# A change to a kernel

A Trainium2 kernel in raw Bass. Each change is traced through the code before it is run; then its result is given, and at the end why.

## The inputs

From the reference program:

~~~python
D_MODEL = 1024
BATCH = 1
SEQ = 256
DEPTH = 2
HEAD_DIM = 64
N_MIXERS = 4
GROUP_HEADS = D_MODEL // HEAD_DIM // N_MIXERS
GROUP_WIDTH = GROUP_HEADS * HEAD_DIM
MIX_WIDTH = N_MIXERS * GROUP_WIDTH
MLA_Q_RANK = 256
MLA_KV_RANK = 128
MLA_NOPE = 64
MLA_ROPE = 32
MLA_V = HEAD_DIM
DIL_CONFIGS = ((128, 1), (512, 4), (2048, 16))
DIFF_QK = HEAD_DIM // 2
DIFF_V = HEAD_DIM
D_FF_DENSE = 2816
N_EXPERTS = 8
TOP_K = 2
D_FF_EXPERT = 3584
N_DENSE = (DEPTH + 1) // 2
N_MOE = DEPTH // 2
ROPE_THETA = 10000.0
NORM_EPS = 1e-6
BLOCK = 128
NEG_INF = -1e30
IN_SIZES = (MLA_Q_RANK, MLA_KV_RANK, MLA_ROPE,
            GROUP_WIDTH, GROUP_WIDTH, GROUP_WIDTH,
            GROUP_WIDTH, GROUP_WIDTH, GROUP_WIDTH, GROUP_HEADS,
            GROUP_WIDTH, GROUP_WIDTH, GROUP_WIDTH)
IN_WIDTH = 2724
kernel_name = 'hybrid_parallel_group_decoder'
_drawn_inputs = setup_inputs
def setup_inputs(seed: int = 0) -> dict:
    key = jax.random.key(seed)
    ks = jax.random.split(key, 24)
    gain = lambda k, shape: 1.0 + _normal(k, shape, 0.01)
    return {
        'x': _normal(ks[0], (BATCH, SEQ, D_MODEL), 1.0),
        'g_mix': gain(ks[1], (DEPTH, D_MODEL)),
        'w_in': _normal(ks[2], (DEPTH, D_MODEL, IN_WIDTH), D_MODEL ** -0.5),
        'b_forget': _normal(ks[3], (DEPTH, GROUP_HEADS), 0.1),
        'g_q_lat': gain(ks[4], (DEPTH, MLA_Q_RANK)),
        'g_kv_lat': gain(ks[5], (DEPTH, MLA_KV_RANK)),
        'w_uq': _normal(ks[6], (DEPTH, MLA_Q_RANK, GROUP_HEADS * (MLA_NOPE + MLA_ROPE)), MLA_Q_RANK ** -0.5),
        'w_ukv': _normal(ks[7], (DEPTH, MLA_KV_RANK, GROUP_HEADS * (MLA_NOPE + MLA_V)), MLA_KV_RANK ** -0.5),
        'lambda_q1': _normal(ks[8], (DEPTH, DIFF_QK), 0.1),
        'lambda_k1': _normal(ks[9], (DEPTH, DIFF_QK), 0.1),
        'lambda_q2': _normal(ks[10], (DEPTH, DIFF_QK), 0.1),
        'lambda_k2': _normal(ks[11], (DEPTH, DIFF_QK), 0.1),
        'g_diff_sub': gain(ks[12], (DEPTH, DIFF_V)),
        'w_out': _normal(ks[13], (DEPTH, MIX_WIDTH, D_MODEL), MIX_WIDTH ** -0.5),
        'g_ffn': gain(ks[14], (DEPTH, D_MODEL)),
        'w_ffn_gate': _normal(ks[15], (N_DENSE, D_MODEL, D_FF_DENSE), D_MODEL ** -0.5),
        'w_ffn_up': _normal(ks[16], (N_DENSE, D_MODEL, D_FF_DENSE), D_MODEL ** -0.5),
        'w_ffn_down': _normal(ks[17], (N_DENSE, D_FF_DENSE, D_MODEL), D_FF_DENSE ** -0.5),
        'w_router': _normal(ks[18], (N_MOE, D_MODEL, N_EXPERTS), D_MODEL ** -0.5),
        'w_exp_gate': _normal(ks[19], (N_MOE, N_EXPERTS, D_MODEL, D_FF_EXPERT), D_MODEL ** -0.5),
        'w_exp_up': _normal(ks[20], (N_MOE, N_EXPERTS, D_MODEL, D_FF_EXPERT), D_MODEL ** -0.5),
        'w_exp_down': _normal(ks[21], (N_MOE, N_EXPERTS, D_FF_EXPERT, D_MODEL), D_FF_EXPERT ** -0.5),
        'g_final': gain(ks[22], (D_MODEL,)),
    }
def setup_inputs(seed=0):
    import zlib
    import numpy as np
    out = dict(_drawn_inputs(seed))
    spreads = {}
    factors = {'g_mix': 3.965,
     'g_q_lat': 8.0,
     'g_kv_lat': 8.0,
     'g_diff_sub': 16.034,
     'g_final': 31.929,
     'g_ffn': 5.279}
    for name, (base, spread) in spreads.items():
        noise = np.random.default_rng([zlib.crc32(name.encode()), seed]).standard_normal(out[name].shape)
        drawn = base * np.exp(spread * noise) if base else spread * noise
        out[name] = jnp.asarray(drawn.astype(out[name].dtype))
    for name, factor in factors.items():
        out[name] = (out[name] * factor).astype(out[name].dtype)
    return out
~~~

## The kernel

This version passes the check below. Parts that the changes do not touch are left out, as marked.

~~~python
import math
from contextlib import ExitStack
import concourse.bass as bass
import numpy as np
from concourse import mybir
F32 = mybir.dt.float32
F32R = mybir.dt.float32r
I32 = mybir.dt.int32
U32 = mybir.dt.uint32
ALU = mybir.AluOpType
ACT = mybir.ActivationFunctionType
AX = mybir.AxisListType
P = 128
D_MODEL, SEQ, DEPTH = 1024, 256, 2
TILES = SEQ // P
KC = D_MODEL // P
HEADS, HEAD_DIM = 4, 64
GROUP = HEADS * HEAD_DIM
Q_RANK, KV_RANK, NOPE, ROT = 256, 128, 64, 32
QK_A = NOPE + ROT
DIFF_QK = 32
IN_WIDTH = 2724
D_FF, D_FF_EXPERT, EXPERTS = 2816, 3584, 8
EPS = 1e-6
NEG = -1e30
DIL_CONFIGS = ((128, 1), (512, 4), (2048, 16))
AUG = HEAD_DIM + 2
CQ, CKV, KR = 0, 256, 384
QB, KB_, VB = 416, 672, 928
QCOL, KCOL, VCOL, FCOL = 1184, 1440, 1696, 1952
QD, KD, VD = 1956, 2212, 2468
# ... lines 32 to 38 stand in the diff
EX_STEPS = D_FF_EXPERT // FW
EX_CHUNKS = 3 * EX_STEPS
assert EX_CHUNKS % RING == 0
SLOTS = 96
ROUNDS = -(-SEQ // SLOTS)
ITEMS = EXPERTS * ROUNDS
# ... lines 45 to 82 left out
MIX_UNITS = 4 * NZ + len(W_UNITS)
# ... lines 84 to 109 left out
def _constants():
# ... lines 111 to 113 left out
    parts = [
# ... lines 115 to 138 left out
def plan_chunks(w):
    chunks = []
    def rows(src):
# ... lines 142 to 181 left out
EX_UNITS = 4 * EX_CHUNKS
# ... lines 183 to 186 left out
EX_BASE = M1_BASE + MIX_UNITS
# ... lines 188 to 193 left out
LAST_ITEM = EXPERTS - 1
EX_POS = {c: i for i, c in enumerate(ff_order(EX_STEPS))}
# ... lines 196 to 227 left out
def build(nc, w, out):
# ... lines 229 to 242 left out
    with ExitStack() as ctx:
        def sb(name, shape, dt=F32):
            return ctx.enter_context(nc.sbuf_tensor(name, shape, dt))
        def sem(name):
            return ctx.enter_context(nc.semaphore(name))
        ps = ctx.enter_context(nc.psum_tensor("ps", [P, 8, 512], F32))
# ... lines 249 to 254 left out
        g_sub = sb("g_sub", [P, DEPTH])
        b_f = sb("b_f", [P, DEPTH, HEADS])
        lam_in = sb("lam_in", [P, 4, DEPTH, DIFF_QK])
        lam_s = sb("lam_s", [P, 2, DEPTH])
        lam_junk = sb("lam_junk", [P, DIFF_QK])
        neg_lam = sb("neg_lam", [P, DEPTH])
        w_r = sb("w_r", [P, KC, EXPERTS])
        g_row = sb("g_row", [P, D_MODEL])
# ... lines 263 to 268 stand in the diff
        row_sum = sb("row_sum", [P, NJ, 8])
        row_inv = sb("row_inv", [P, NJ, 8])
        lat_ss = sb("lat_ss", [P, TILES, 2])
# ... lines 272 to 277 left out
        top_i = sb("top_i", [P, TILES, 8], U32)
        top_f = sb("top_f", [P, TILES, 8])
        route = sb("route", [P, 4, TILES])
# ... lines 281 to 287 stand in the diff
        x = sb("x", [P, TILES, D_MODEL])
        hn = sb("hn", [P, TILES, D_MODEL])
        y = hn
        hT = sb("hT", [P, KC, SEQ])
# ... lines 292 to 309 left out
        last_acts = sb("last_acts", [P, 2, FW], F32R)
# ... lines 311 to 318 left out
        sel = sb("sel", [P, TILES, P])
        back_id = sb("back_id", [P, 1 + TILES])
        xgT_cols = [hTs[:, :, :, :].rearrange("p i c n -> p (i c n)")[:, b * 2 * KC * P:(b + 1) * 2 * KC * P].rearrange(
            "p (i c n) -> p i c n", i=2, c=KC) for b in range(2)]
        xgTs = [cols[:, :, :, 0:SLOTS] for cols in xgT_cols]
        def ff_rows(s, i):
            return acts[:, i, :] if s < FF_STEPS - 1 else last_acts[:, i, :]
        actT_cols = [acts[:, :, b * FW:(b + 1) * FW].rearrange("p i (q n) -> p i q n", q=4) for b in range(2)]
        ex_actTs = [cols[:, :, :, 0:SLOTS] for cols in actT_cols]
        ex_act = [ff_act[0:SLOTS, b * FW:(b + 1) * FW] for b in range(2)]
# ... lines 329 to 334 stand in the diff
        def cst(name):
            a, n = CONST[name]
            return const[:, a:a + n]
        ident, tri, ones = cst("ident"), cst("tri"), cst("ones")
# ... lines 339 to 352 left out
        x_done = sem("x_done")
        x_half = [sem(f"x_half_{l}") for l in range(DEPTH)]
        dve_c, act_c, pool_c = sem("dve_c"), sem("act_c"), sem("pool_c")
        lam_sum, lam_exp = sem("lam_sum"), sem("lam_exp")
        def per_layer(name):
            return [sem(f"{name}_{l}") for l in range(DEPTH)]
# ... lines 359 to 391 left out
        unit_done = sem("unit_done")
# ... lines 393 to 403 left out
        grow_in = sem("grow_in")
# ... lines 405 to 409 left out
        meta_in = sem("meta_in")
# ... lines 411 to 421 left out
        eo_done = sem("eo_done")
        scattered = sem("scattered")
        back_done = sem("back_done")
# ... lines 425 to 430 stand in the diff
            a = GAIN_AT["g_ffn" if n % 2 else "g_mix"] + (n // 2) * KC
            return g_cols[:, a:a + KC]
        def bc(ap, axis, shape):
# ... lines 434 to 466 left out
        def xcols(h):
            return slice(h * 512, (h + 1) * 512)
        def gate_of(i):
            r, e = divmod(i, EXPERTS)
            return meta[0:SLOTS, r, e, 2:3].bitcast(F32)
        def scatters_before(i):
            return i if i <= LAST_ITEM else i - 1
# ... lines 474 to 478 left out
        def _(sp):
            def slot_free(n):
# ... lines 481 to 483 left out
                if k >= RING_A and not any(m >= (FF_AT if l == 0 else EX_AT) for m in before):
                    sp.wait_ge(y_done[l], NJ)
# ... lines 486 to 505 left out
            for dst, src in first:
                sp.dma_start(dst, src).then_inc(first_in, 16)
            (_, shape, _, src), = chunks[0]
            for u in range(4):
                sp.dma_start(slot_view(0, 0, shape)[:, 2 * u:2 * u + 2, :], src[:, 2 * u:2 * u + 2, :]).then_inc(z0_in[u], 16)
# ... lines 511 to 521 left out
            for dst, src in rest:
                sp.dma_start(dst, src).then_inc(rest_in, 16)
            sp.dma_start(const[:, head:], w["const"][:, head:]).then_inc(const_in, 16)
# ... lines 525 to 533 left out
            for dst, src in small:
                sp.dma_start(dst, src).then_inc(small_in, 16)
# ... lines 536 to 541 left out
            def expert_chunk(i, e, c):
# ... lines 543 to 545 left out
                sp.wait_ge(lo_done, i * EX_UNITS + (EX_BASE + 4 * (c - RING + 1)))
                kind, s = ff_order(EX_STEPS)[c % EX_CHUNKS]
                if kind == "d":
                    dst = slot_view(n, 0, (4, D_MODEL))
                    src = down_w[:, bass.ds(e * FQ + 4 * s, 4), :]
                else:
                    dst = slot_view(n, 0, (KC, FW))
                    src = (gate_w if kind == "g" else up_w)[:, bass.ds(e * KC, KC), s * FW:(s + 1) * FW]
                sp.dma_start(dst, src).then_inc(slot_in[chunk_slot(n)], 16)
            def expert_items(first):
                with sp.Fori(first, first + EXPERTS - 1) as i:
                    for c in range(1, EX_CHUNKS):
                        expert_chunk(i, i - first, c)
                    expert_chunk(i, i - first + 1, EX_CHUNKS)
                last = first + EXPERTS - 1
# ... lines 561 to 569 stand in the diff
            count = sp.value_load(most_i[0:1, 0:1], min_val=0, max_val=SEQ)
            with sp.If(count > SLOTS):
# ... lines 572 to 580 stand in the diff
            def link(ins):
                links[0] += 1
                ins.then_inc(pool_c, 1)
                pool.wait_ge(pool_c, links[0])
            def rsqrt_mean(dst, src, n, width, signal):
                link(pool.tensor_scalar(dst, src, 1.0 / n, EPS, ALU.mult, ALU.add))
                pool.tensor_tensor(dst, dst, half_neg[:, 0:width], ALU.pow).then_inc(signal, 1)
            def norm(n):
                for t in range(TILES):
                    pool.wait_ge(sq_done, TILES * n + t + 1)
                    rsqrt_mean(rstd[:, n, t:t + 1], sumsq[:, n, t:t + 1], D_MODEL, 1, rstd_done)
            def rope_b_tile(l, t):
# ... lines 593 to 600 left out
                pool.tensor_tensor(v, a, b, ALU.add).then_inc(rope_b[l], 1)
            def mixer(l):
# ... lines 603 to 607 left out
                pool.tensor_tensor(flat, flat, half_neg[:, 0:4], ALU.pow).then_inc(lat_rs[l], 1)
# ... lines 609 to 616 left out
                for t in range(TILES):
                    pool.wait_ge(z_done[l], 2 * 4 + t + 1)
                    q = z[:, t, QCOL:QCOL + GROUP].rearrange("p (h d) -> p h d", h=HEADS)
                    pool.tensor_scalar(qC[:, t, :, 0:HEAD_DIM], q, HEAD_DIM ** -0.5, None,
                                       ALU.mult).then_inc(augq_done[l], 1)
            def token_rows():
                for t in range(TILES):
                    pool.wait_ge(hn_done, 2 * t + 2)
                    pool.dma_start(hn_d[t * P:(t + 1) * P, :], hn[:, t, :]).then_inc(hn_out, 16)
                pool.dma_start(g_row[:, :], w["g_final"].partition_broadcast(P)).then_inc(grow_in, 16)
            def slot_table():
                pool.wait_ge(slots_done, 1)
                pool.wait_ge(empty_out, 16 * ROUNDS)
# ... lines 630 to 634 left out
                for r in range(ROUNDS):
                    pool.dma_start(meta[0:SLOTS, r, :, :].rearrange("p e k -> p (e k)"),
                                   slots_d.rearrange("(r p e) k -> r p (e k)", r=ROUNDS, p=SLOTS)[r]).then_inc(meta_in, 16)
                pool.wait_ge(meta_in, 16 * ROUNDS)
            def gather(i):
                r, e = divmod(i, EXPERTS)
                pool.wait_ge(xg_ps, i)
                pool.indirect_dma_start(xg, None, hn_d, bass.IndirectOffsetOnAxis(ap=meta[0:SLOTS, r, e, 0:1], axis=0),
# ... lines 643 to 649 stand in the diff
            def reload():
# ... lines 651 to 668 stand in the diff
                norm(2 * l + 1)
                if l == 0:
                    pool.dma_start(g_row[:, :], w["g_ffn"][1].partition_broadcast(P)).then_inc(grow_in, 16)
                    pool.wait_ge(empty_done, 1)
                    for r in range(ROUNDS):
                        pool.dma_start(slots_d.rearrange("(r p e) k -> r p (e k)", r=ROUNDS, p=SLOTS)[r],
                                       empty_i[0:SLOTS, :]).then_inc(empty_out, 16)
            token_rows()
            pool.memset(acts[:, :, :].rearrange("p i (q n) -> p (i q) n", n=P)[:, :, SLOTS:P].bitcast(F32), 0.0).then_inc(unused_clear, 1)
            slot_table()
            pool.wait_ge(hn_out, 16 * TILES)
            for i in range(LAST_ITEM):
                gather(i + 1)
                if i == 0:
# ... lines 683 to 689 stand in the diff
                more_rounds()
        @block.scalar
        def _(act):
            links = [0]
            def link(ins):
                links[0] += 1
                ins.then_inc(act_c, 1)
                act.wait_ge(act_c, links[0])
            def squares(n, t):
                act.activation(hn[:, t, :], x[:, t, :], ACT.Square, accum_out=sumsq[:, n, t:t + 1]).then_inc(sq_done, 1)
            def norm_squares(l, t):
                n = 2 * l + 1
                act.wait_ge(x_done, 2 * (n - 1) + t + 1)
# ... lines 703 to 707 left out
            def mixer_high(l, j):
# ... lines 709 to 714 left out
                if v >= UNITS:
                    act.wait_ge(unit_done, v + 1 - UNITS)
                act.activation(as_block(ex_unit(v, 2 * wid)[0], 2), src, ACT.Copy).then_inc(hi_done, 1)
            def mixer(l):
                def z_chunk(c, t):
# ... lines 720 to 722 left out
                    else:
                        act.wait_ge(unit_done, mixer_unit(l, 4 * c + 3) + 1)
# ... lines 725 to 729 left out
                    if c == NZ - 1:
                        act.activation(kC[:, t, :, 0:HEAD_DIM], as_block(ps[:, t, 0:GROUP], HEADS), ACT.Copy,
                                       scale=rms).then_inc(aug_done[l], 1)
                        a += GROUP
                    first = Z_COLS[c][0]
                    act.activation(z[:, t, a:b], ps[:, t, a - first:b - first], ACT.Copy,
                                   scale=rms).then_inc(z_done[l], 1)
                def exps(k):
                    act.wait_ge(max_done[l], k + 1)
                    _, _, n, _, nk = JOBS[k]
                    for s in range(n):
                        e = E[:, k % 2, s * nk:(s + 1) * nk]
                        ins = act.activation(e, e, ACT.Exp, bias=neg_max[:, k, s:s + 1],
                                             accum_out=row_sum[:, k, s:s + 1])
# ... lines 744 to 819 left out
            def dense_chunk(kind, s, first=0, last=4):
# ... lines 821 to 823 left out
                for v, src in ff_parts(kind, s)[first:last]:
                    if v >= UNITS:
                        act.wait_ge(unit_done, v + 1 - UNITS)
                    dst = ex_unit(v, src.shape[1] * src.shape[2])[0]
                    act.activation(as_block(dst, src.shape[1]), src, ACT.Copy).then_inc(hi_done, 1)
            def expert_chunk(i, c, first=0, last=4):
# ... lines 830 to 832 left out
                for u in range(first, last):
                    v = EX_BASE + 4 * c + u
                    act.wait_ge(unit_done, i * EX_UNITS + (v + 1 - UNITS))
                    act.activation(ex_unit(v)[0], ex_part(c, u), ACT.Copy).then_inc(hi_done, 1)
            def high(n, b, src):
                t, half = tile_half(n, b)
                act.activation(hTs[:, 0, 4 * half:4 * half + 4, t * P:(t + 1) * P], src, ACT.Copy).then_inc(hTh_done, 1)
# ... lines 840 to 843 left out
            def dense_ff():
                after = tasks(FF_STEPS, 1)
                for n, (kind, s) in enumerate(ff_order(FF_STEPS)):
                    if n:
                        dense_chunk(kind, s)
                    for what, j in after.get(n, ()):
# ... lines 850 to 853 left out
                        elif what == "parts":
                            act.wait_ge(ff_ad, j + 1)
                            if 0 < j < FF_STEPS - 1:
                                act.wait_ge(unit_done, FF_UNIT[("d", j - 1)] + ff_quarters(j - 1))
                            act.activation(ff_rows(j, 0)[:, 0:nq * SEQ], ff_act[:, 0:nq * SEQ], ACT.Copy).then_inc(ff_ah, 1)
            def silu(n):
                i, j = divmod(n, EX_STEPS)
                act.wait_ge(unit_done, i * EX_UNITS + EX_BASE + 4 * EX_POS[("g", j)] + 4)
                if n >= 2:
                    act.wait_ge(actT_ps, n - 1)
                act.activation(ex_act[n % 2], ps[0:SLOTS, 0, :], ACT.Silu).then_inc(silu_done, 1)
            def act_high(n):
                act.wait_ge(actT_ps, n + 1)
                act.activation(ex_actTs[n % 2][:, 0], turned_act(n),
                               ACT.Copy).then_inc(acth_done, 1)
            def first_high(half):
# ... lines 870 to 874 left out
                act.activation(xgTs[0][:, 0, at], xg_bank()[:, at], ACT.Copy).then_inc(xgh_done if half else first_h, 1)
            def token_high(i):
                act.wait_ge(xg_ps, i + 1)
                act.activation(xgTs[i % 2][:, 0], xg_bank(), ACT.Copy).then_inc(xgh_done, 1)
            def gate_exps():
# ... lines 880 to 891 stand in the diff
            def expert_items(first):
                after = tasks(EX_STEPS)
                last = first + EXPERTS - 1
                for i in range(first, last + 1):
                    for c in range(1, EX_CHUNKS):
                        if c == 1 and i > first:
                            expert_chunk(i, c, 0, 1)
                            put_out(i - 1, 1)
                            expert_chunk(i, c, 1, 4)
                        elif c == EX_CHUNKS - 1:
                            expert_chunk(i, c, 0, 1)
                            act_high(i * EX_STEPS + EX_STEPS - 1)
# ... lines 904 to 906 left out
                        for what, j in after.get(c, ()):
                            if what == "silu":
                                silu(i * EX_STEPS + j)
                            elif what == "parts" and j < EX_STEPS - 1:
                                act_high(i * EX_STEPS + j)
                        if c == turn_at(i) + 1 and i < last:
# ... lines 913 to 935 stand in the diff
                for r in range(1, ROUNDS):
# ... lines 937 to 943 stand in the diff
            def link(ins):
                links[0] += 1
                ins.then_inc(dve_c, 1)
                dve.wait_ge(dve_c, links[0])
            def turned(n, b):
# ... lines 949 to 951 left out
                dve.tensor_tensor(hT[:, 4 * half:4 * half + 4, t * P:(t + 1) * P],
                                  ps[:, 2 + b % 2, :].rearrange("p (c n) -> p c n", c=4), g,
                                  ALU.mult).then_inc(hT_done, 1)
            def token_rows(t, h):
                dve.wait_ge(grow_in, 16)
                dve.wait_ge(rstd_done, TILES * 3 + t + 1)
                dve.scalar_tensor_tensor(hn[:, t, xcols(h)], x[:, t, xcols(h)], rstd[:, 3, t:t + 1], g_row[:, xcols(h)],
                                         ALU.mult, ALU.mult).then_inc(hn_done, 1)
# ... lines 960 to 976 left out
            def mixer(l):
# ... lines 978 to 980 left out
                def latents():
# ... lines 982 to 996 left out
                    for t in range(TILES):
                        dve.tensor_scalar(latn[:, t, 0:Q_RANK], z[:, t, CQ:CQ + Q_RANK],
                                          lat_r[:, t, 0:1], None, ALU.mult)
                        dve.tensor_scalar(latn[:, t, Q_RANK:], z[:, t, CKV:CKV + KV_RANK],
                                          lat_r[:, t, 1:2], None, ALU.mult).then_inc(lat_done[l], 1)
# ... lines 1002 to 1052 left out
                def output(k):
# ... lines 1054 to 1057 left out
                    dst = y[:, t, c0:c0 + nh * HEAD_DIM]
# ... lines 1059 to 1111 left out
                def wide_turned(step, i):
                    rows = QK_A if step == "QA" else AUG
# ... lines 1114 to 1226 left out
            def dense_ff():
# ... lines 1228 to 1232 left out
                for n, (kind, s) in enumerate(ff_order(FF_STEPS)):
                    if n:
                        dense_chunk(kind, s)
                    for what, j in after.get(n, ()):
# ... lines 1237 to 1247 left out
                        elif what == "act":
                            dve.wait_ge(ff_sd, j + 1)
                            dve.wait_ge(unit_done, FF_UNIT[("u", j)] + nq)
                            dve.tensor_tensor(ff_act[:, 0:nq * SEQ].rearrange("p (b n) -> p b n", n=512),
                                              ff_act[:, 0:nq * SEQ].rearrange("p (b n) -> p b n", n=512),
                                              ps[:, 2:2 + nq // 2, :], ALU.mult).then_inc(ff_ad, 1)
# ... lines 1254 to 1258 left out
                dve.wait_ge(x_done, 2)
                for t in range(TILES):
                    for h in range(2):
                        if (t, h) == (TILES - 1, 1):
                            dve.wait_ge(unit_done, FF_BASE + FF_UNITS)
# ... lines 1264 to 1267 left out
                    ins.then_inc(x_done, 1)
            def route_tile(t):
# ... lines 1270 to 1275 left out
                dve.scalar_tensor_tensor(chosen[:, t, :], cst("iota8"), top_f[:, t, 1:2], hot[:, 0, t, :],
                                         ALU.is_equal, ALU.add).then_inc(chosen_done, 1)
            def place_tile(t):
                dve.wait_ge(rank_ps, t + 1)
                link(dve.tensor_tensor(place[:, t, :], ps[:, RANK_BANK[t], 0:EXPERTS], chosen[:, t, :], ALU.mult))
                dve.tensor_scalar(sel[:, t, 0:SLOTS], cst("iota1")[:, 0:SLOTS], place[:, t, 0:1], None, ALU.is_equal).then_inc(sel_done, 1)
            def slot_facts():
                dve.tensor_tensor(route[:, 0, :], top[:, :, 1], top[:, :, 0], ALU.subtract).then_inc(top_done, 1)
# ... lines 1284 to 1296 left out
            def slot_gates():
# ... lines 1298 to 1300 left out
                link(dve.reciprocal(gates[:, 0, :], route[:, 2, :]))
                dve.tensor_tensor(gates[:, 1, :], route[:, 1, :], gates[:, 0, :], ALU.mult).then_inc(slots_done, 1)
            def count_tokens():
                dve.wait_ge(count_ps, 1)
                link(dve.tensor_reduce(most[:, :], ps[:, 2, 0:EXPERTS], AX.X, ALU.max))
                dve.tensor_copy(most_i[:, :], most[:, :]).then_inc(count_done, 1)
            def back_rows():
                dve.wait_ge(meta_in, 16 * ROUNDS)
                link(dve.tensor_copy(back_id[0:SLOTS, 0:1], meta[0:SLOTS, 0, LAST_ITEM, 1:2]))
                for t in range(TILES):
# ... lines 1311 to 1318 stand in the diff
                dve.wait_ge(unit_done, i * EX_UNITS + EX_BASE + 4 * EX_POS[("u", j)] + 4)
                dve.tensor_tensor(ex_act[n % 2], ex_act[n % 2], ps[0:SLOTS, 1, :], ALU.mult).then_inc(act_done, 1)
            def act_low(n):
# ... lines 1322 to 1334 left out
            def expert_items(first):
                after = tasks(EX_STEPS)
                last = first + EXPERTS - 1
                for i in range(first, last + 1):
                    for c in range(1, EX_CHUNKS):
# ... lines 1340 to 1349 left out
                        if "parts" in now:
                            act_low(now["parts"])
                        if c == turn_at(i) + 2 and i < last:
                            token_low(i + 1)
                        if c == TURN_AT and i == LAST_ITEM:
                            back_rows()
# ... lines 1356 to 1372 stand in the diff
                                             ALU.mult, ALU.mult).then_inc(out_ready, 1)
            def gain_rest():
                dve.wait_ge(g_ps, 2)
                dve.tensor_copy(g_cols[:, GAIN_HEAD:], ps[:, 7, GAIN_HEAD:GAIN_ROWS]).then_inc(g_done, 1)
                dve.wait_ge(g_done, 2)
                for l in range(DEPTH):
                    a = GAIN_AT["g_diff_sub"] + l
                    ins = dve.tensor_scalar(g_sub[:, l:l + 1], g_cols[:, a:a + 1], 1.0 - (0.8 - 0.6 * math.exp(-0.3 * l)),
                                            None, ALU.mult)
# ... lines 1382 to 1389 left out
            def lambdas():
                dve.wait_ge(lam_exp, 1)
                link(dve.tensor_tensor(neg_lam[:, :], lam_s[:, 1, :], lam_s[:, 0, :], ALU.subtract))
                for l in range(DEPTH):
                    link(dve.tensor_scalar(neg_lam[:, l:l + 1], neg_lam[:, l:l + 1],
                                           -(0.8 - 0.6 * math.exp(-0.3 * l)), None, ALU.add))
# ... lines 1396 to 1399 left out
            for l in range(DEPTH):
                mixer(l)
                if l == 0:
# ... lines 1403 to 1409 stand in the diff
                for r in range(1, ROUNDS):
# ... lines 1411 to 1417 stand in the diff
                for b in bs:
                    t, half = tile_half(n, b)
                    if n % 2 and half == 0:
                        pe.wait_ge(x_half[n // 2], t + 1)
                    elif n:
                        pe.wait_ge(x_done, 2 * (n - 1) + t + 1)
# ... lines 1424 to 1435 left out
            def three(dst, a, b, first, last):
                for i, (ia, ib) in enumerate(((0, 0), (0, 1), (1, 0))):
                    ins = pe.matmul(dst, a[ia], b[ib], start=(first and i == 0), stop=(last and i == 2))
                return ins
            def mixer(l):
# ... lines 1441 to 1449 left out
                def z_unit(j, tiles=range(TILES)):
                    c, u = divmod(j, 4)
                    ks, wid, parts = mixer_parts(j)
# ... lines 1453 to 1455 left out
                    for t in tiles:
# ... lines 1457 to 1467 left out
                        elif t == TILES - 1:
                            ins.then_inc(unit_done, 1)
                def w_unit(j, tiles=range(TILES)):
                    h, _ = W_UNITS[j - 4 * NZ]
                    ks, _, parts = mixer_parts(j)
# ... lines 1473 to 1500 left out
                def scores(k):
# ... lines 1502 to 1509 left out
                    for s in range(n):
                        if g in "AC":
                            rows = QK_A if g == "A" else AUG
# ... lines 1513 to 1554 left out
                for text in PE_START[l] + PE_ORDER + PE_END[l]:
# ... lines 1556 to 1609 left out
                    elif step in ("QA", "QC"):
                        t, qk = divmod(at[0], 2)
                        if step == "QA":
# ... lines 1613 to 1616 left out
                            rows = QK_A
                        else:
                            pe.wait_ge((aug_done if qk else augq_done)[l], t + 1)
                            pe.wait_ge(bt_done[l], BATCH["CS"][0] + 1)
                            src, rows = (kC if qk else qC)[:, t], AUG
# ... lines 1622 to 1658 left out
            def dense_ff():
# ... lines 1660 to 1678 left out
                for kind, s in ff_order(FF_STEPS):
# ... lines 1680 to 1689 left out
                    for q in range(nq):
# ... lines 1691 to 1697 left out
                        parts = ex_unit(v)
# ... lines 1699 to 1702 left out
                        else:
                            first = 0 if kind == "g" else 2
                            dst = ps[:, first + q // 2, (q % 2) * SEQ:(q % 2 + 1) * SEQ]
# ... lines 1706 to 1743 left out
            def unit(i, c, u):
                v = EX_BASE + 4 * c + u
                pe.wait_ge(lo_done, i * EX_UNITS + v + 1)
                return ex_unit(v)
            def product(i, kind, j):
# ... lines 1749 to 1751 left out
                for u in range(4):
                    if (n, kind, u) == (0, "g", 2):
                        pe.wait_ge(xgT_done, 1)
                    parts = unit(i, EX_POS[(kind, j)], u)
# ... lines 1756 to 1759 left out
                    ins.then_inc(unit_done, 1)
            def turn(n):
# ... lines 1762 to 1764 left out
                for q in range(4):
                    ins = pe.transpose(turned_act(n)[:, q, :], ex_act[n % 2][:, q * P:(q + 1) * P], ident[0:SLOTS, 0:SLOTS])
                ins.then_inc(actT_ps, 1)
            def down(i, j, quarters):
                n = i * EX_STEPS + j
                pe.wait_ge(actl_done, n + 1)
                if n == 0:
                    pe.wait_ge(unused_clear, 1)
# ... lines 1773 to 1786 stand in the diff
                for i in range(first, last + 1):
                    if i:
                        pe.wait_ge(xgT_done, i + 1)
                    else:
                        pe.wait_ge(first_l, 1)
                    for c, (kind, s) in enumerate(ff_order(EX_STEPS)):
                        if c == turn_at(i) and i < last:
                            turn_tokens(i + 1)
                        if kind == "d" and s == EX_STEPS - 2:
                            down(i, s, range(0, SPLIT_DOWN))
                            turn(i * EX_STEPS + EX_STEPS - 1)
# ... lines 1798 to 1800 left out
                        else:
                            product(i, kind, s)
                        for what, j in after.get(c, ()):
# ... lines 1804 to 1815 stand in the diff
                mixer(l)
                if l == 0:
                    dense_ff()
# ... lines 1819 to 1822 left out
            with pe.If(count > SLOTS):
                for r in range(1, ROUNDS):
# ... lines 1825 to 1851 left out
~~~

## The check

Each version is built for the chip and then run in the instruction-level simulator with its race detector on. The run must end, and the outputs must be finite and agree with the reference within bounds. A version can fail by a data race, a semaphore race, a deadlock, NaN or inf, wrong values, a read of memory that it has not written, or a refusal by the build. The simulator fills memory that was never written with NaN and refuses most reads of bytes that still belong to an earlier tile.

## Change 1, to the kernel above

~~~diff
--- before.py
+++ after.py
@@ -32,7 +32,7 @@
 Z_COLS = ((0, 416), (QD, VD), (VD, IN_WIDTH), (QB, VB), (VB, KCOL), (KCOL, FCOL))
 NZ = len(Z_COLS)
 RING = 7
-PAD = 24
+PAD = 0
 SLOT = 4096
 FW = 512
 FF_STEPS = -(-D_FF // FW)
@@ -263,6 +263,9 @@
         sumsq = sb("sumsq", [P, 2 * DEPTH + ROUNDS, TILES])
         rstd = sb("rstd", [P, 2 * DEPTH + ROUNDS, TILES])
         half_neg = sb("half_neg", [P, 16])
+        fin_ss = sb("fin_ss", [P, 2, TILES])
+        fin_e = sb("fin_e", [P, TILES])
+        fin_rstd = sb("fin_rstd", [P, TILES])
         empty_i = sb("empty_i", [P, 3 * EXPERTS], U32)
         meta = sb("meta", [P, ROUNDS, EXPERTS, 3], U32)
         neg_max = sb("neg_max", [P, NJ, 8])
@@ -281,7 +284,6 @@
         hot = sb("hot", [P, 4, TILES, EXPERTS])
         most = sb("most", [P, 1])
         most_i = sb("most_i", [P, 1], I32)
-        line = sb("line", [P, PAD])
         ring_a = sb("ring_a", [P, RING_A, SLOT])
         split = sb("split", [P, UNITS, 2, 1024], F32R)
         hTs = sb("hTs", [P, 2, KC, SEQ], F32R)
@@ -329,6 +331,10 @@
         xg = hn[0:SLOTS, 0, :]
         ex_out = hn[0:SLOTS, 1, :]
         r_row, r_wide = hn[:, 0, 0:SEQ], hn[:, 1, 0:SEQ].rearrange("p (t n) -> p t n", t=TILES)
+        spare = xgT_cols[(LAST_ITEM + 1) % 2].rearrange("p i c n -> p i (c n)")
+        last_hi, last_lo = spare[0:SLOTS, 0, 0:FW], spare[0:SLOTS, 1, 0:FW]
+        sel_r = last_acts[:, 0, 0:TILES * P].rearrange("p (t n) -> p t n", t=TILES)
+        x_g = hT[:, 0:4, :].rearrange("p (h c) n -> p h (c n)", h=2)
         hn_d = nc.dram_tensor("hn_rows", (SEQ, D_MODEL), F32).ap()
         xy_d = nc.dram_tensor("xy_rows", (SEQ + P, D_MODEL), F32).ap()
         slots_d = nc.dram_tensor("slot_rows", (ROUNDS * SLOTS * EXPERTS, 3), U32).ap()
@@ -425,6 +431,10 @@
         back_ps = sem("back_ps")
         x_back = [sem(f"x_back{t}") for t in range(TILES)]
         out_ready = sem("out_ready")
+        last_half = sem("last_half")
+        back_h, back_l = sem("back_h"), sem("back_l")
+        x_last, fin_sq, fin_r = sem("x_last"), sem("fin_sq"), sem("fin_r")
+        xg_0, xg_1, out_act = sem("xg_0"), sem("xg_1"), sem("out_act")
         stored = sem("stored")
         block = ctx.enter_context(nc.Block())
         def gains(n):
@@ -561,9 +571,13 @@
                 for c in range(1, EX_CHUNKS):
                     expert_chunk(last, EXPERTS - 1, c)
             def store():
-                for t in range(TILES):
-                    sp.wait_ge(out_ready, t + 1)
-                    sp.dma_start(out[0].rearrange("(t p) d -> p t d", p=P)[:, t, :], hn[:, t, :]).then_inc(stored, 16)
+                rows = out[0].rearrange("(t p) d -> p t d", p=P)
+                for h in range(2):
+                    sp.wait_ge(out_act, h + 1)
+                    if h == 1:
+                        sp.wait_ge(out_ready, 1)
+                        sp.dma_start(rows[:, 0, :], hn[:, 0, :]).then_inc(stored, 16)
+                    sp.dma_start(rows[:, 1, xcols(h)], hn[:, 1, xcols(h)]).then_inc(stored, 16)
             expert_chunk(0, 0, 0)
             expert_items(0)
             sp.wait_ge(count_done, 1)
@@ -572,9 +586,9 @@
                 for r in range(1, ROUNDS):
                     expert_chunk(r * EXPERTS - 1, 0, EX_CHUNKS)
                     expert_items(r * EXPERTS)
-                sp.wait_ge(out_ready, 2 * TILES)
+                sp.wait_ge(out_ready, 1 + TILES)
             store()
-            sp.wait_ge(stored, 16 * TILES)
+            sp.wait_ge(stored, 16 * 3)
         @block.gpsimd
         def _(pool):
             links = [0]
@@ -643,7 +657,7 @@
                                         ).then_inc(xg_in, 16)
             def scatter(i):
                 r, e = divmod(i, EXPERTS)
-                pool.wait_ge(eo_done, 2 * (i + 1))
+                pool.wait_ge(eo_done, 2 * (i + 1) - (1 if i > LAST_ITEM else 0))
                 pool.indirect_dma_start(xy_d, bass.IndirectOffsetOnAxis(ap=meta[0:SLOTS, r, e, 1:2], axis=0),
                                         ex_out, None, compute_op=ALU.add).then_inc(scattered, 16)
                 pool.wait_ge(scattered, 16 * (scatters_before(i) + 1))
@@ -651,18 +665,19 @@
                 for t in range(TILES):
                     pool.dma_start(x[:, t, :], xy_d[t * P:(t + 1) * P, :]).then_inc(x_back[t], 16)
             def more_rounds():
-                pool.wait_ge(x_done, 2 * (2 * DEPTH))
+                pool.wait_ge(x_last, 2 * TILES)
                 for t in range(TILES):
                     pool.dma_start(xy_d[t * P:(t + 1) * P, :], x[:, t, :]).then_inc(xy_again, 16)
                 pool.wait_ge(xy_again, 16 * TILES)
-                pool.wait_ge(out_ready, TILES)
+                pool.wait_ge(out_ready, 1)
+                pool.wait_ge(out_act, 2)
                 gather(EXPERTS)
                 for i in range(EXPERTS, ITEMS):
                     if i + 1 < ITEMS:
                         gather(i + 1)
                     scatter(i)
                 reload()
-                norm(2 * DEPTH + 1)
+                norm(2 * DEPTH)
             link(pool.memset(half_neg[:, :], -0.5))
             for l in range(DEPTH):
                 mixer(l)
@@ -683,7 +698,15 @@
                     pool.wait_ge(xy_out, 16 * (TILES + 1))
                 scatter(i)
             reload()
-            norm(2 * DEPTH)
+            pool.wait_ge(grow_in, 32)
+            pool.wait_ge(x_last, 2)
+            pool.tensor_tensor(x_g[:, 0, :], x[:, 1, xcols(0)], g_row[:, xcols(0)], ALU.mult).then_inc(xg_0, 1)
+            pool.wait_ge(fin_sq, 2)
+            link(pool.tensor_scalar(fin_e[:, :], fin_ss[:, 0, :], EPS, None, ALU.add))
+            for t in range(TILES):
+                pool.wait_ge(fin_sq, 3 + t)
+                pool.tensor_scalar(fin_rstd[:, t:t + 1], fin_ss[:, 1, t:t + 1], fin_e[:, t:t + 1], half_neg[:, 0:1], ALU.add,
+                                      ALU.pow).then_inc(fin_r, 1)
             pool.wait_ge(count_done, 1)
             count = pool.value_load(most_i[0:1, 0:1], min_val=0, max_val=SEQ)
             with pool.If(count > SLOTS):
@@ -880,12 +903,29 @@
                 act.wait_ge(top_done, 1)
                 for t in range(TILES):
                     act.activation(route[:, 1, t:t + 1], route[:, 0, t:t + 1], ACT.Exp, scale=rstd[:, 3, t:t + 1]).then_inc(route_exp, 1)
+            def last_out():
+                act.wait_ge(meta_in, 16 * ROUNDS)
+                act.wait_ge(last_half, 1)
+                act.activation(last_hi, ps[0:SLOTS, 2, :], ACT.Copy, scale=gate_of(LAST_ITEM)).then_inc(back_h, 1)
+                act.wait_ge(unit_done, EXPERTS * EX_UNITS + EX_BASE)
+                act.wait_ge(scattered, 16 * LAST_ITEM)
+                act.activation(ex_out[:, xcols(1)], ps[0:SLOTS, 3, :], ACT.Copy, scale=gate_of(LAST_ITEM)).then_inc(eo_done, 1)
+            def last_norm():
+                for h in range(2):
+                    for t in range(TILES):
+                        act.wait_ge(x_last, 2 * h + t + 1)
+                        act.activation(hn[:, t, xcols(h)], x[:, t, xcols(h)], ACT.Square, scale=D_MODEL ** -0.5,
+                                       accum_out=fin_ss[:, h, t:t + 1]).then_inc(fin_sq, 1)
+                act.wait_ge(fin_r, 2)
+                for h in range(2):
+                    act.wait_ge(xg_1 if h else xg_0, 1)
+                    act.activation(hn[:, 1, xcols(h)], x_g[:, h, :], ACT.Copy, scale=fin_rstd[:, 1:2]).then_inc(out_act, 1)
             def put_out(i, h):
                 if h == 0:
                     act.wait_ge(unit_done, (i + 1) * EX_UNITS + EX_BASE)
                     act.wait_ge(meta_in, 16 * ROUNDS)
                     if i == EXPERTS:
-                        act.wait_ge(out_ready, TILES)
+                        act.wait_ge(out_ready, 1)
                     elif scatters_before(i):
                         act.wait_ge(scattered, 16 * scatters_before(i))
                 act.activation(ex_out[:, xcols(h)], ps[0:SLOTS, 2 + h, :], ACT.Copy, scale=gate_of(i)).then_inc(eo_done, 1)
@@ -913,23 +953,23 @@
                             token_high(i + 1)
                     if i < last:
                         expert_chunk(i, EX_CHUNKS)
-                    put_out(i, 0)
+                    if i == LAST_ITEM:
+                        last_out()
+                    else:
+                        put_out(i, 0)
                 if last != LAST_ITEM:
                     put_out(last, 1)
-            def final_squares(n):
+            def final_squares():
+                act.wait_ge(scattered, 16 * scatters_before(ITEMS))
                 for t in range(TILES):
-                    if n == 2 * DEPTH:
-                        act.wait_ge(x_done, 2 * (n - 1) + t + 1)
-                    else:
-                        act.wait_ge(x_back[t], 16 * 2)
-                        act.wait_ge(scattered, 16 * scatters_before(ITEMS))
-                    squares(n, t)
+                    act.wait_ge(x_back[t], 16 * 2)
+                    squares(2 * DEPTH, t)
             for l in range(DEPTH):
                 mixer(l)
                 if l == 0:
                     dense_ff()
             expert_items(0)
-            final_squares(2 * DEPTH)
+            last_norm()
             act.wait_ge(count_done, 1)
             count = act.value_load(most_i[0:1, 0:1], min_val=0, max_val=SEQ)
             with act.If(count > SLOTS):
@@ -937,7 +977,7 @@
                     expert_chunk(r * EXPERTS, 0)
                     token_high(r * EXPERTS)
                     expert_items(r * EXPERTS)
-                final_squares(2 * DEPTH + 1)
+                final_squares()
         @block.vector
         def _(dve):
             links = [0]
@@ -1311,8 +1351,9 @@
                     ins = dve.tensor_scalar(back_id[0:SLOTS, t + 1:t + 2], back_id[0:SLOTS, 0:1], float(1 - P * t), None, ALU.add)
                 link(ins)
                 for t in range(TILES):
-                    dve.tensor_scalar(sel[0:SLOTS, t, :], cst("iota1")[0:SLOTS, :], back_id[0:SLOTS, t + 1:t + 2], None,
-                                      ALU.is_equal).then_inc(back_done, 1)
+                    for dst in (sel, sel_r):
+                        dve.tensor_scalar(dst[0:SLOTS, t, :], cst("iota1")[0:SLOTS, :], back_id[0:SLOTS, t + 1:t + 2], None,
+                                          ALU.is_equal).then_inc(back_done, 1)
             def act_times(n):
                 i, j = divmod(n, EX_STEPS)
                 dve.wait_ge(silu_done, n + 1)
@@ -1356,17 +1397,25 @@
                     if i < last:
                         expert_chunk(i, EX_CHUNKS)
             def add_last():
-                dve.wait_ge(unit_done, EXPERTS * EX_UNITS + EX_BASE)
-                dve.wait_ge(scattered, 16 * LAST_ITEM)
-                dve.tensor_scalar(ex_out[:, xcols(1)], ps[0:SLOTS, 3, :], gate_of(LAST_ITEM), None, ALU.mult).then_inc(eo_done, 1)
+                dve.wait_ge(back_h, 1)
+                dve.scalar_tensor_tensor(last_lo, ps[0:SLOTS, 2, :], gate_of(LAST_ITEM), last_hi.bitcast(F32), ALU.mult,
+                                         ALU.subtract).then_inc(back_l, 1)
                 for t in range(TILES):
                     dve.wait_ge(x_back[t], 16)
-                    for h in range(2):
-                        dve.wait_ge(back_ps, 2 * t + h + 1)
-                        ins = dve.tensor_tensor(x[:, t, xcols(h)], x[:, t, xcols(h)], ps[:, 4 * t + h, :], ALU.add)
-                    ins.then_inc(x_done, 1)
-            def final_rows(n):
+                for h in range(2):
+                    for t in range(TILES):
+                        dve.wait_ge(back_ps, 2 * h + t + 1)
+                        dve.tensor_tensor(x[:, t, xcols(h)], x[:, t, xcols(h)], ps[:, 4 * t + h, :], ALU.add).then_inc(x_last, 1)
+            def last_norm():
                 dve.wait_ge(grow_in, 32)
+                dve.wait_ge(x_last, 4)
+                dve.tensor_tensor(x_g[:, 1, :], x[:, 1, xcols(1)], g_row[:, xcols(1)], ALU.mult).then_inc(xg_1, 1)
+                dve.wait_ge(fin_sq, 2)
+                dve.wait_ge(fin_r, 1)
+                dve.scalar_tensor_tensor(hn[:, 0, :], x[:, 0, :], fin_rstd[:, 0:1], g_row[:, :], ALU.mult,
+                                         ALU.mult).then_inc(out_ready, 1)
+            def final_rows():
+                n = 2 * DEPTH
                 for t in range(TILES):
                     dve.wait_ge(rstd_done, TILES * n + t + 1)
                     dve.scalar_tensor_tensor(hn[:, t, :], x[:, t, :], rstd[:, n, t:t + 1], g_row[:, :],
@@ -1403,7 +1452,7 @@
                     dense_ff()
             expert_items(0)
             add_last()
-            final_rows(2 * DEPTH)
+            last_norm()
             dve.wait_ge(count_done, 1)
             count = dve.value_load(most_i[0:1, 0:1], min_val=0, max_val=SEQ)
             with dve.If(count > SLOTS):
@@ -1411,7 +1460,7 @@
                     expert_chunk(r * EXPERTS, 0)
                     token_low(r * EXPERTS)
                     expert_items(r * EXPERTS)
-                final_rows(2 * DEPTH + 1)
+                final_rows()
         @block.tensor
         def _(pe):
             def norm_T(n, bs=range(4)):
@@ -1773,14 +1822,26 @@
                 if n == 0:
                     pe.wait_ge(count_done, 1)
                 elif j == 0:
-                    pe.wait_ge(eo_done, 2 * i)
+                    pe.wait_ge(eo_done, 2 * i - (1 if i > LAST_ITEM else 0))
+                ends = (2, 3) if n == (LAST_ITEM + 1) * EX_STEPS - 1 else ()
                 for q in quarters:
+                    if q in ends:
+                        continue
                     parts = unit(i, EX_POS[("d", j)], q)
                     for h in range(2):
                         ins = three(ps[:, 2 + h, :], [actT_cols[n % 2][:, p, q, :] for p in range(2)],
                                     [p[:, xcols(h)] for p in parts],
                                     j == 0 and q == 0, j == EX_STEPS - 1 and q == 3)
                     ins.then_inc(unit_done, 1)
+                if ends:
+                    both = [unit(i, EX_POS[("d", j)], q) for q in ends]
+                    for h in range(2):
+                        for q, parts in zip(ends, both):
+                            ins = three(ps[:, 2 + h, :], [actT_cols[n % 2][:, p, q, :] for p in range(2)],
+                                        [p[:, xcols(h)] for p in parts], False, q == 3)
+                        if h == 0:
+                            ins.then_inc(last_half, 1)
+                    ins.then_inc(unit_done, 2)
             def expert_items(first):
                 after = tasks(EX_STEPS)
                 last = first + EXPERTS - 1
@@ -1804,12 +1865,15 @@
                             if what == "act" and j < EX_STEPS - 1:
                                 turn(i * EX_STEPS + j)
             def add_last():
-                pe.wait_ge(back_done, TILES)
-                pe.wait_ge(eo_done, 2 * EXPERTS)
+                pe.wait_ge(back_done, 2 * TILES)
+                pe.wait_ge(back_l, 1)
                 for t in range(TILES):
-                    for h in range(2):
-                        pe.matmul(ps[:, 4 * t + h, :], sel[0:SLOTS, t, :], ex_out[:, xcols(h)],
-                                  start=True, stop=True).then_inc(back_ps, 1)
+                    pe.matmul(ps[:, 4 * t, :], sel_r[0:SLOTS, t, :], last_hi, start=True, stop=False)
+                    pe.matmul(ps[:, 4 * t, :], sel_r[0:SLOTS, t, :], last_lo, start=False, stop=True).then_inc(back_ps, 1)
+                pe.wait_ge(eo_done, 2 * EXPERTS - 1)
+                for t in range(TILES):
+                    pe.matmul(ps[:, 4 * t + 1, :], sel[0:SLOTS, t, :], ex_out[:, xcols(1)],
+                              start=True, stop=True).then_inc(back_ps, 1)
             pe.wait_ge(first_in, FIRST_IN)
             pe.transpose(ps[:, 7, 0:GAIN_HEAD], g_rows[0:GAIN_HEAD, :], ident[0:GAIN_HEAD, 0:GAIN_HEAD]).then_inc(g_ps, 1)
             for l in range(DEPTH):
~~~

### Trace

1. Hunks in order.
- `PAD` goes 24 to 0 and `line` is removed.
- `fin_ss`, `fin_e` and `fin_rstd` are added.
- New views: `spare`/`last_hi`/`last_lo` (in `hTs`), `sel_r` (in `last_acts`), `x_g` (in `hT`).
- New semaphores: `last_half`, `back_h`, `back_l`, `x_last`, `fin_sq`, `fin_r`, `xg_0`, `xg_1`, `out_act`.
- SP: three stores instead of two, with new counts.
- Pool: `scatter` count, `more_rounds` waits, final rsqrt.
- ACT: `last_out`, `last_norm`, `put_out`, `final_squares`.
- DVE: `sel_r` rows, `add_last` by halves, `last_norm`, `final_rows`.
- PE: `down` regroups quarters 2 and 3 of the last item, and `add_last` uses a high/low product for half 0.

2. Space and shapes. `line` gave back 96 bytes per partition. The new tensors hold 16 + 8 + 8 = 32 bytes, or 96 if each is rounded to 32. Growth is nil. `hT[:, 0:4, :]` is 4 x 256 = 1024 elements, viewed as 2 x 512. `sel_r` takes 256 of `last_acts`' 512 columns. `spare` is [P, 2, 1024], and each of `last_hi` and `last_lo` takes 512 columns of one row. All fit. Whether a left-out line uses `PAD` cannot be seen.

3. `down`. EX_STEPS = 3584/512 = 7. `ends` is (2, 3) only when n = 8*7-1 = 55, so i = 7, j = 6. Quarters 0 and 1 run as before. Then `both` waits for `lo_done` of quarters 2 and 3 together. Can that block? ACT converts unit v3 once `unit_done >= v3 + 1 - UNITS`, and PE has reached v3 - 1 by then. That needs UNITS of at least 2. The value is left out, but `if v >= UNITS` with chunks of four units points to more. Bank 2 takes q=2 then q=3 with start False, and `last_half` rises on its final matmul. Bank 3 follows, and `then_inc(unit_done, 2)` restores the total EXPERTS*EX_UNITS + EX_BASE. The split call in the printed loop is for s = EX_STEPS-2, so j = 6 is not cut there.

4. Increment of 2. The Trainium skill's overview says compute semaphores step by 1, while DMA ones step by 16. Does a step of 2 break a wait? All waits are `wait_ge`, and only PE increments `unit_done`. No wait needs equality. Whether the builder objects to 2 is a small remaining risk.

5. `last_out`. It waits `meta_in`, then `last_half` 1, and reads bank 2 while PE may write bank 3. The PSUM page makes collisions per bank and quadrant, so different banks are clean. `last_hi` lies in `xgT_cols[0]`. Who still reads it? Items 0, 2, 4, 6 use buffer 0 and item 7 uses `xgTs[7 % 2]`, buffer 1. PE finished item 6 before `last_half`, and its matmuls complete in order. ACT then waits the full `unit_done` and `scattered` 16*7 before writing `ex_out` half 1, so the item-6 scatter has finished reading.

6. `last_lo`. DVE waits `back_h` 1, so ACT's read of bank 2 is over. It reads one PSUM tensor and one SBUF tensor, with `gate_of(7)` as pointer scalar. All start at partition 0. `meta` was waited for in `back_rows`. DVE and ACT both write F32R, so the PE operands are produced in their own dtype. The low part is the product less the rounded high part, so `sel_r` times both restores nearly fp32 precision.

7. PE `add_last`. `back_done`: two tiles times two destinations = 4 = `2 * TILES`. Half 0 no longer waits for `eo_done`. Are banks 0 and 4 free? `back_l` follows every earlier DVE instruction and, through `back_h`, every earlier ACT read of item 7. The silu reads of bank 0 and turned reads are among them. Each pair starts True then adds False in its own bank. Half 1 waits `eo_done` 15: items 0 to 6 give 14, `last_out` gives 1. `back_ps` rises 1, 2 for half 0 and 3, 4 for half 1. DVE waits `2 * h + t + 1` = 1, 2, 3, 4 and reads banks 0, 4, 1, 5. These match.

8. `sel_r` bytes. `last_acts` belongs to the dense layer's last step through `ff_rows`. Expert activations use `acts`. DVE writes rows 0:96 at item 7, long after PE passed the dense layer, and PE reads exactly rows 0:96. Lines 311 to 318 are left out, so any other alias of `last_acts` cannot be judged.

9. ACT squares. `x_last` 1 and 2 are half 0 of tiles 0 and 1; 3 and 4 are half 1. The write to `hn[:, 1, xcols(0)]` covers `ex_out` half 0, whose last reader, scatter 6, ACT has waited for. Does the write to `hn[:, 1, xcols(1)]` hit PE's read of `ex_out` half 1? It waits `x_last` 4, which follows `back_ps` 4, so both PE reads are over. `hn[:, 0]` was `xg`, turned by PE earlier.

10. Pool's part. `fin_e` waits `fin_sq` 2 and reads both half-0 sums. `link` waits it out. `fin_rstd` for t waits `fin_sq` 3 + t, the half-1 sum of t. Scale 1/sqrt(1024) squared gives sum/1024, then + EPS and power -0.5: the reciprocal of the RMS value. The two pointer scalars are both fp32, so they have the same dtype, as required where stated for DVE. The older code raised powers by `tensor_tensor`, so this `tensor_scalar` form on Pool is the one new kind of instruction. No printed rule forbids it. `x_g[:, 0]` waits `grow_in` 32 (both loads) and `x_last` 2. DVE meanwhile changes only half 1 of x. The old `hT` readers precede the whole expert phase.

11. DVE output. It waits only `fin_sq` 2 before writing all of `hn[:, 0, :]`, while ACT's third square writes `hn[:, 0, xcols(1)]`. Is that a race? It also waits `fin_r` 1, and Pool raises that after `fin_sq` 3. So the third square is complete by transitivity. Its own adds to x are closed by `x_last` 4.

12. ACT output. `fin_r` 2 follows `fin_sq` 4, so its earlier squares into `hn[:, 1]` have landed. `xg_0` and `xg_1` guard `x_g`. Increments on `out_act` are 1, 2. SP stores half 0 of tile 1 after 1, then tile 0 after `out_ready` 1 and half 1 after 2. Three stores make 48 = `16 * 3`, and all output bytes are covered.

13. Further rounds. Item 8: PE waits 16 - 1 = 15, scatter waits 18 - 1 = 17 = 15 + 2. `out_ready` ends at 1 + 2 = 3 = `1 + TILES`. `norm(4)` waits `sq_done` 9 and 10; norms 0 to 3 gave 8, and `final_squares` gives two more. Pool gathers over `hn[:, 0]` only after `out_ready` 1 and `out_act` 2. `token_high(8)` reuses buffer 0 after `xg_ps` 9, behind PE's `add_last`. The counts hold.

14. Removed waits. `x_done` now stops at 6, and each printed waiter for 7 or 8 was changed to `x_last`. DVE's old `unit_done` and `scattered` waits moved to ACT with the write they guarded.

15. Weighing. No fault is found. The riskiest new access is DVE's write of `hn[:, 0, :]` against ACT's third square, closed by `dve.wait_ge(fin_r, 1)` behind Pool's `fin_sq` 3. What remains is build acceptance of the Pool power form and of the increment by 2. The expected outcome is a pass.

Verdict before the run: it passes the check (chance of passing: 83 in 100).

### Result

The version was refused by the build.

~~~text
AssertionError: tensor_scalar on nc.gpsimd: op0=add and op1=pow must each be one of bypass, add, subtract, mult, max, min, is_equal, is_gt, is_ge, is_le, is_lt, the Pool engine's TENSOR_SCALAR op set (neuron-cc: NCC_IXCG966 "Instruction engine check failed (Pool)"; a bit-vector op pair is a Vector-engine-only form there, NCC_IBIR766). not_equal and the bit-vector ops run on nc.vector.tensor_scalar; divide, pow, mod and abs_max on neither engine's tensor_scalar
  line 1913, in kernel: build(nc, w, out)
  line 592, in build: @block.gpsimd
  line 708, in _: pool.tensor_scalar(fin_rstd[:, t:t + 1], fin_ss[:, 1, t:t + 1], fin_e[:, t:t + 1], half_neg[:, 0:1], ALU.add,
~~~

## Trying a fix

The build stops at line 708, the change's `pool.tensor_scalar(fin_rstd[:, t:t + 1], ...)`, with `op0=add and op1=pow`. The message lists the operations that Pool's `tensor_scalar` takes; `pow` is absent, and neither engine's `tensor_scalar` has it. Lines 592 and 1913 are only the enclosing callers. Step 10 of the trace named this form as new but took it as allowed. The older `rsqrt_mean` adds in `tensor_scalar`, closes that with `link`, and raises in `tensor_tensor` against `half_neg`. The repair must supply the half-1 sum plus `fin_e`, then the power, with a wait between the two because the second reads the first's output. Splitting at this place keeps the engine, `fin_e`, and both `fin_r` increments. No other printed `tensor_scalar` uses `ALU.pow`.

~~~diff
--- before.py
+++ after.py
@@ -706,6 +706,6 @@
             for t in range(TILES):
                 pool.wait_ge(fin_sq, 3 + t)
-                pool.tensor_scalar(fin_rstd[:, t:t + 1], fin_ss[:, 1, t:t + 1], fin_e[:, t:t + 1], half_neg[:, 0:1], ALU.add,
-                                      ALU.pow).then_inc(fin_r, 1)
+                link(pool.tensor_tensor(fin_e[:, t:t + 1], fin_e[:, t:t + 1], fin_ss[:, 1, t:t + 1], ALU.add))
+                pool.tensor_tensor(fin_rstd[:, t:t + 1], fin_e[:, t:t + 1], half_neg[:, 0:1], ALU.pow).then_inc(fin_r, 1)
             pool.wait_ge(count_done, 1)
             count = pool.value_load(most_i[0:1, 0:1], min_val=0, max_val=SEQ)
~~~

Both operations now have the form that `rope_b_tile` and `rsqrt_mean` already use on Pool. `link` orders the add before the power, and its count stays consistent for the later `norm`. Only Pool touches `fin_e`, each tile has its own column, and `fin_r` still rises twice. No space is added. The remaining risk is a fault that the build refusal hid, such as the increment of `unit_done` by 2, the F32R views, or an alias in left-out lines. Chance of passing: 80 in 100.

The patched version passed the check.

The run confirms that Pool builds with a linked `tensor_tensor` add followed by the power, and that the whole version then passes; it was not run on a chip. The patch cures the fault for the check. It gives up only the fused add and power: each tile now takes two Pool instructions with a wait between them, since the power reads what the add wrote. Both `fin_r` increments and the change's overlap stay.

## Why change 1 failed

What each op of a Pool `tensor_scalar` may be is a fixed set, and pow is outside it. This rule comes from the message. Moving the line to `nc.vector` would not have helped, since the message puts pow in neither engine's `tensor_scalar`. Before the change, Pool took every final power through `norm` and `rsqrt_mean`, whose `tensor_scalar` holds only mult and add and whose pow stands in `tensor_tensor`.

On a chip. The build refuses this version, so no program exists and nothing reaches a chip.

The trace in hindsight. Step 10 had the right line and closed it wrongly. It noted that "The older code raised powers by `tensor_tensor`, so this `tensor_scalar` form on Pool is the one new kind of instruction", then settled on "No printed rule forbids it", which is closing a step on the absence of a rule. The printed code held a hint: `rsqrt_mean` spends a second instruction on `tensor_tensor(dst, dst, half_neg[:, 0:width], ALU.pow)` with a tensor of -0.5. The mixer's `pool.tensor_tensor(flat, flat, half_neg[:, 0:4], ALU.pow)` does likewise. A constant exponent kept as a tensor suggests that the scalar form may not be available. Step 15 then ranked the DVE write of `hn[:, 0, :]` as the riskiest access, left the power form among what remains, and wrongly expected a pass.

Step 4's worry about the builder did not come true: the patched version keeps `ins.then_inc(unit_done, 2)` and passes.

To carry over. When a change gives a Pool `tensor_scalar` an operation that it did not hold before, check each op against that instruction's own op set: pow in `tensor_tensor` on the same engine does not show that `tensor_scalar` takes it. A kernel that keeps a constant exponent as a tensor is a hint that the scalar form may be refused.
